# Row maxima split between VectorE and a TensorE–GpSimd path, with new load sizes, a halved last row and late stores

A Trainium2 kernel in Tile, reviewed for correctness before it was run.

## The reference

~~~python
import numpy as np
def setup_inputs():
    batch, seq, dim = 32, 512, 1024
    return {
        "x": np.random.randn(batch, seq, dim).astype(np.float32),
    }
def reference(x: np.ndarray) -> np.ndarray:
    return np.max(x, axis=-1).astype(np.float32)
import numpy as _np_drawn
_drawn = setup_inputs
def setup_inputs():
    _np_drawn.random.seed(38369560)
    return _drawn()
~~~

## The kernel before

This version passed the check below.

~~~python
from contextlib import ExitStack
import concourse.bass as bass
import concourse.tile as tile
from concourse import bass_utils, mybir
from concourse._compat import with_exitstack
F32 = mybir.dt.float32
BLOCKS = [
    [14, 14, 12, 11, 9, 8, 8, 7, 6, 5, 4, 4, 4, 3, 3],
    [2, 2, 2, 2, 2, 1, 1, 1, 1, 1, 1],
]
RING = 46
@with_exitstack
def kernel_body(
    ctx: ExitStack,
    tc: tile.TileContext,
    x: bass.AP,
    out: bass.AP,
):
    nc = tc.nc
    P = 128
    X = mybir.AxisListType.X
    xf = x.flatten_outer_dims()
    N, D = xf.shape
    I = N // P
    of = out.flatten_outer_dims()
    once = ctx.enter_context(tc.tile_pool(name="once", bufs=1))
    ring = once.tile([P, RING, D], F32)
    res = once.tile([P, I], F32)
    at = first = 0
    for loads in BLOCKS:
        S = sum(loads)
        xb = xf[first * P:(first + S) * P, :].rearrange("(p i) d -> p i d", p=P)
        b = 0
        for g in loads:
            if at + g > RING:
                at = 0
            xc = ring[:, at:at + g, :]
            nc.sync.dma_start(out=xc, in_=xb[:, b:b + g, :])
            nc.vector.reduce_max(out=res[:, first + b:first + b + g], in_=xc, axis=X)
            at += g
            b += g
        dst = bass.AP(tensor=of.tensor, offset=of.offset + first * P, ap=[[S, P], [1, S]])
        nc.scalar.dma_start(out=dst, in_=res[:, first:first + S])
        first += S
    assert first == I
_INS = ['x']
_OUTS = [((32, 512), 'float32')]
def kernel(**inputs):
    import numpy as _np
    import concourse.bacc as _bacc
    import concourse.tile as _tile
    from concourse import mybir as _mybir
    from concourse.bass_utils import run_bass_kernel_spmd as _run
    nc = _bacc.Bacc("TRN2", target_bir_lowering=False, num_devices=1)
    arrays, args = {}, []
    for name in _INS:
        a = _np.ascontiguousarray(inputs[name])
        if a.dtype.kind in "iu":
            a = a.astype(_np.int64)
        arrays[f"in_{name}_dram"] = a
        args.append(nc.dram_tensor(f"in_{name}_dram", a.shape, _mybir.dt.from_np(a.dtype), kind="ExternalInput").ap())
    for i, (shape, dtype) in enumerate(_OUTS):
        dt = _mybir.dt.from_np(_np.dtype(dtype))
        args.append(nc.dram_tensor(f"out_{i}_dram", shape, dt, kind="ExternalOutput").ap())
    with _tile.TileContext(nc) as tc:
        kernel_body(tc, *args)
    r = _run(nc, [arrays], core_ids=[0])
    got = tuple(r.results[0][f"out_{i}_dram"] for i in range(len(_OUTS)))
    return got[0]
~~~

## The change

The kernel takes the maximum of each 1024-wide row, and the change takes eight of the 128 row columns off VectorE. Those rows are transposed on TensorE in blocks of 128, copied out by ScalarE, reduced across partitions by GpSimd, and turned back with one-row transposes so that VectorE has only eight values per row left to reduce. The turn-backs are traced one row or one load later and the final small reductions one to six loads later, so that neither queue waits for GpSimd at once. The last row arrives in two halves to shorten the tail, and the first store is held behind the loads.

~~~diff
--- before.py
+++ after.py
@@ -2,14 +2,17 @@
 import concourse.bass as bass
 import concourse.tile as tile
 from concourse import bass_utils, mybir
 from concourse._compat import with_exitstack
+from concourse import bass_isa
+from concourse.masks import make_identity
 F32 = mybir.dt.float32
 BLOCKS = [
-    [14, 14, 12, 11, 9, 8, 8, 7, 6, 5, 4, 4, 4, 3, 3],
-    [2, 2, 2, 2, 2, 1, 1, 1, 1, 1, 1],
+    [(15, 0, -1), (14, 0, -1), (14, 0, -1), (15, 0, -1), (15, 0, -1), (13, 0, -1), (12, 3, 7), (8, 1, 9), (6, 2, 12)],
+    [(4, 1, 14), (2, 0, -1), (2, 1, 17), (1, 0, -1), (1, 0, -1), (1, 0, -1), (1, 0, -1), (1, 0, -1), (1, 0, -1), (1, 0, -1)],
 ]
-RING = 46
+RING = 45
+SYNC = mybir.DependencyInfo(mybir.DependencyClass.Sync, mybir.DependencyReason.DATA)
 @with_exitstack
 def kernel_body(
     ctx: ExitStack,
     tc: tile.TileContext,
@@ -20,30 +23,88 @@
     P = 128
     X = mybir.AxisListType.X
     xf = x.flatten_outer_dims()
     N, D = xf.shape
+    H = D // 2
+    C = D // P
     I = N // P
     of = out.flatten_outer_dims()
     once = ctx.enter_context(tc.tile_pool(name="once", bufs=1))
+    turn = ctx.enter_context(tc.tile_pool(name="turn", bufs=2))
+    allr = ctx.enter_context(tc.tile_pool(name="allr", bufs=2))
+    psum = ctx.enter_context(tc.tile_pool(name="psum", bufs=3, space=bass.MemoryType.PSUM))
+    psmall = ctx.enter_context(tc.tile_pool(name="psmall", bufs=2, space=bass.MemoryType.PSUM))
     ring = once.tile([P, RING, D], F32)
     res = once.tile([P, I], F32)
-    at = first = 0
+    ident = once.tile([P, P], F32)
+    PAD = 16
+    tail = once.tile([P, PAD + H], F32)
+    backs = []
+    due = {}
+    def by_gpsimd(rows, cols, m):
+        back = psmall.tile([P, m, C], F32)
+        for k in range(m):
+            ps = psum.tile([P, D], F32)
+            for c in range(C):
+                nc.tensor.transpose(
+                    out=ps[:, c * P:(c + 1) * P],
+                    in_=rows[:, k, c * P:(c + 1) * P],
+                    identity=ident,
+                )
+            sb = turn.tile([P, D], F32)
+            nc.scalar.copy(out=sb, in_=ps)
+            top = allr.tile([P, D], F32)
+            nc.gpsimd.partition_all_reduce(top, sb, P, bass_isa.ReduceOp.max)
+            run(backs)
+            def turn_back(top=top, k=k):
+                for c in range(C):
+                    nc.tensor.transpose(
+                        out=back[:, k, c:c + 1],
+                        in_=top[0:1, c * P:(c + 1) * P],
+                        identity=ident[0:1, 0:1],
+                    )
+            backs.append(turn_back)
+        return lambda: nc.vector.reduce_max(out=cols, in_=back, axis=X)
+    def run(calls):
+        while calls:
+            calls.pop(0)()
+    at = first = j = 0
+    views = []
     for loads in BLOCKS:
-        S = sum(loads)
+        S = sum(n for n, m, w in loads) + (loads is BLOCKS[-1])
         xb = xf[first * P:(first + S) * P, :].rearrange("(p i) d -> p i d", p=P)
+        dst = bass.AP(tensor=of.tensor, offset=of.offset + first * P, ap=[[S, P], [1, S]])
+        views.append((dst, res[:, first:first + S]))
         b = 0
-        for g in loads:
-            if at + g > RING:
+        for n, m, w in loads:
+            if at + n > RING:
                 at = 0
-            xc = ring[:, at:at + g, :]
-            nc.sync.dma_start(out=xc, in_=xb[:, b:b + g, :])
-            nc.vector.reduce_max(out=res[:, first + b:first + b + g], in_=xc, axis=X)
-            at += g
-            b += g
-        dst = bass.AP(tensor=of.tensor, offset=of.offset + first * P, ap=[[S, P], [1, S]])
-        nc.scalar.dma_start(out=dst, in_=res[:, first:first + S])
+            xc = ring[:, at:at + n, :]
+            nc.sync.dma_start(out=xc, in_=xb[:, b:b + n, :])
+            cols = res[:, first + b:first + b + n]
+            if m:
+                due.setdefault(w, []).append(by_gpsimd(xc[:, n - m:, :], cols[:, n - m:], m))
+            else:
+                run(backs)
+            if j == 0:
+                nc.gpsimd.tensor_copy(out=ident[:, 0:1], in_=xc[:, 0, 0:1])
+                make_identity(nc, ident)
+            if n > m:
+                reduce = nc.vector.reduce_max(out=cols[:, :n - m], in_=xc[:, :n - m, :], axis=X)
+            run(due.get(j, []))
+            at += n
+            b += n
+            j += 1
         first += S
     assert first == I
+    half = ring[:, at, :H]
+    nc.sync.dma_start(out=half, in_=xb[:, b, :H])
+    nc.sync.dma_start(out=tail[:, PAD:], in_=xb[:, b, H:])
+    nc.vector.reduce_max(out=tail[:, PAD - 1:PAD], in_=half, axis=X)
+    nc.vector.reduce_max(out=res[:, I - 1:], in_=tail[:, PAD - 1:], axis=X)
+    store = nc.scalar.dma_start(out=views[0][0], in_=views[0][1])
+    tc.add_manual_dep(store.ins, reduce.ins.name, SYNC, reason="behind the loads")
+    nc.scalar.dma_start(out=views[1][0], in_=views[1][1])
 _INS = ['x']
 _OUTS = [((32, 512), 'float32')]
 def kernel(**inputs):
     import numpy as _np
~~~

## The check

The check is the build for the chip, then a run in the instruction-level simulator with its race detector on. The run must end, and the outputs must be finite and agree with the reference within bounds. The ways it can end:

A. it passes
B. a data race: two accesses to the same memory (SBUF, PSUM or DRAM) that nothing orders, a PSUM bank conflict among them
C. a semaphore race: a wait that different increments can meet, or an increment or clear that is not ordered with a wait and can change what the wait sees
D. deadlock or hang: instructions wait on each other for ever, whether the build finds the cycle, the simulator stops, or the run times out
E. NaN or inf turns up in an output or on the way
F. wrong values: finite, but they differ from the reference by more than the check allows
G. a read of memory that was never written or still holds another tile's data, or an access out of bounds
H. the build refuses the kernel: no space, an operand or instruction that the hardware rules do not allow, or a check of the builder such as low-precision accumulation
I. the chip stops the program with an error

## The review, before the run

**Coverage.** The first block sums to 15+14+14+15+15+13+12+8+6 = 112. The second sums to 15, and `(loads is BLOCKS[-1])` makes it 16, so `first == I` holds at 128. After the loop `b` is 15, so `xb[:, b, :H]` and `xb[:, b, H:]` are the missing row, which belongs in column 112+15 = 127, `res[:, I - 1:]`. The store patterns use S = 112 and S = 16, and the last element is 14336+127·16+15 = 16383. Safe.

**Ring.** Starts are 0, 15, 29, then 0, 15, 30, then 0, 12, 20, 26, 30, 32, 34 and up to 40; the half row takes slot 41 of 45. Rows that TensorE reads (loads 6 to 11) are never overwritten. Earlier reuse is the same tracked overlap as before.

**Space.** SBUF per partition is 184320 (ring) + 512 + 512 + 2112 + 2·4096 + 2·4096 = 203840 bytes. The Trainium skill's SBUF page gives about 208 KiB usable, or 212992. PSUM: `psum` takes 3 × 2 banks and `psmall` 2 × 1, exactly eight. Each 128-column transpose stays inside one bank.

**Deferred calls.** `turn_back` binds `top` and `k` by default arguments; `back` and `cols` belong to each call of `by_gpsimd`.
- Load 6 (m=3, w=7): its last turn-back is run inside load 7's `by_gpsimd`, before `run(due.get(7))`.
- Load 7 (w=9) is turned back in load 8.
- Load 8 (w=12) is finished in load 9.
- Load 9 (w=14) is turned back in load 10.
- Load 11 (w=17) is turned back in load 12.

Every `back` is therefore fully written before its reduction is traced, and j reaches 18, so no due entry is lost.

**Slots.** `top` has two slots. When `top` k is written, k−2 has already been read by its turn-back, so two suffice. `sb` and `ps` are consumed in order by GpSimd and ScalarE.

`back`, with two slots, is the least trusted place. Load 8's first write needs load 6's slot, freed by the reduction traced in load 7. Load 9's needs load 7's, freed in load 9. Load 11's first write is traced in load 12 while loads 8 and 9 hold both slots, and load 8's reader `run(due[12])` is traced just after it. That reader sits on VectorE and depends only on turn-backs from loads 8 and 9. It can be scheduled while TensorE waits, so there is no cycle, and no later TensorE work is stuck behind that write.

**Layout.** `ps[d, c*P+p]` is row p, element c·128+d. The all-reduce gives the block maximum in every partition. The transpose of `top[0:1, ...]` against `ident[0:1, 0:1]` is [1,128] to [128,1], and reducing over C finishes the row. All copies and maxima are fp32.

**PSUM bits and banks.** Several transposes share a bank, but none accumulates; the Trainium skill's PSUM page says clearing the bits leaves the data. Reads of `ps` and `back` follow their writers through tile dependencies, and pool slots are in separate banks.

**Identity.** The GpSimd copy into `ident[:, 0:1]` ties the build to load 0, and `make_identity` then writes the whole tile. The first transpose is traced at load 6.

**Tail.** VectorE writes column 15 and the DMA columns 16 to 527. The last reduction reads 15 to 527, so every byte is written and both producers are tracked.

**Manual edge.** The store waits for the last loop `reduce` (load 18, which has n > m). That reduction does not depend on the store. The store's data dependencies on `res[:, 0:112]` remain.

The remaining doubt is in builder rules: `partition_all_reduce` on a [128,1024] tile, the one-column fp32 transpose, and the `Sync` dependency class.

Chances: A 83%, B 2%, C 1%, D 4%, E 0.5%, F 2%, G 1.5%, H 5.5%, I 0.5%.

Forecast: A

## The result

The version passed the check. It also gave the right result on a Trainium2 chip.

## Why

The version passed, so the points below explain why each risky place holds. No variant with a part left out was run; every slip named here is not run.

**Deferred turn-backs.** A row's final reduction must be traced after all turn-backs that fill its `back`. The calls leave `backs` at two places: `run(backs)` inside `by_gpsimd`, and the `else: run(backs)` for loads with m = 0.

Counting `j` from 0, the reductions come no earlier than they may:
- Load 6's last turn-back is traced in load 7, and w = 7. It is emitted inside `by_gpsimd`, ahead of `run(due.get(j, []))`.
- Load 7's is traced in load 8, w = 9.
- Load 8's is traced in load 9, w = 12.
- Load 9's is traced in load 10, w = 14.
- Load 11's is traced in load 12, w = 17.

With w = 6 for load 6, the reduction would have been traced before the last column of `back` was written. Load 11 is the last load with m > 0, so without the `else` branch its turn-back would never be emitted. A w above 18 would never come due and would leave columns of `res` unwritten.

**Closure.** `def turn_back(top=top, k=k)` fixes both names when the function is defined. Within one load, `run(backs)` comes after `top` is rebound for the next row. In a load with m > 1, a late-bound version would turn the next row back into the next row's column and leave column 0 of `back` unwritten.

**PSUM slots.** `ps` takes two banks, times three buffers; `back` takes one bank, times two. That is eight of eight, so a fourth `ps` buffer would not fit.

The tight moment for `back` is load 12. In code order, load 11's turn-back (the waiter) comes first, while the tiles of loads 8 and 9 hold both slots. Load 8's reduction, which frees one, follows in the same trip through `run(due.get(j, []))`. It runs on VectorE, and its turn-backs were traced by load 9. TensorE has nothing else that VectorE needs first, so the wait ends.

**`top` slots.** Each all-reduce that needs the slot of `top` two rows earlier is traced after that row's turn-back. Two buffers therefore suffice.

**Ring.** Load 6 starts again at slot 0, and loads 6 to 18 fill slots 0 to 40 once. The half row goes to slot 41, which no TensorE row uses. The slot was last used by load 5, so the transfer must wait for load 5's reduction; that is an ordinary tracked overlap.

**Tail.** `tail[:, PAD - 1:PAD]` receives the first half's maximum, and the transfer fills `tail[:, PAD:]`. The last reduction reads exactly `tail[:, PAD - 1:]`, that is 513 written values. Columns 0 to 14 stay unwritten, and a read of the whole tile would have taken them in.

**Store patterns.** S for the second block includes the extra row, `+ (loads is BLOCKS[-1])`, so the partition stride is 16 in both `xb` and `dst`. Without that term S would be 15, `first` would end at 127, and `assert first == I` would stop the build.

**Manual edge.** `reduce` is last bound in load 18, where n > m. It depends on no store, so the edge closes no cycle and holds the first store back.

**Not settled.** The bodies of `make_identity` and `partition_all_reduce`, and the flags that `transpose` sets, are not shown. The correct result is consistent with an identity written whole and transposes that do not accumulate. It does not show that fp32 values come through the transposes bit for bit, only that they agree within the check's bounds. Whether the change is faster is not shown either.

## On a chip

A simulator pass need not settle every ordering on silicon. One to check is a VectorE instruction reading what the one before it wrote (the pair of reductions on `tail` here): for two such pairs, a one-column statistic used as the next instruction's scalar operand and a copy of the end of a tile just written, the Trainium skill's VectorE page reports stale reads when no semaphore stands between them. Here the framework is left to place that wait, and the reported chip run gave the right result. How many runs that was is not shown.

## The review in hindsight

The forecast was right. The deciding step was the load-by-load list under "Deferred calls", closed by "Every `back` is therefore fully written before its reduction is traced, and j reaches 18, so no due entry is lost." That counting, together with the slot argument for load 11's `back`, answered two failures that the deferred calls could have brought: a read of unwritten PSUM and a slot deadlock. The review's own chances put the builder rules (H) above both.

The slot argument was sound because it asked which instruction frees the slot and whether that instruction depends on the waiter, and did not stop at the fact that the waiter is traced first.

One step rested on less than it said. "`make_identity` then writes the whole tile" quotes no line, since the helper's body is not printed. If column 0 had kept the copied input values, `ident` would not have been an identity. The correct result supports the claim, but the review could have listed it among its remaining doubts next to `partition_all_reduce`.

## What to carry to other kernels

When work is queued as closures and emitted in later trips, list for each item the trip that emits its writes and the trip that emits its read, and check that something flushes the last item. For a pool with few slots, find the moment when every slot is held, name the instruction that frees one, and check that this instruction does not depend on the waiter. When a row is split off a regular block, recheck that the block's stride counts it in both the load and the store pattern.
